# A change to a kernel

A Trainium2 kernel in raw Bass. Each change is traced through the code before it is run; then its result is given, and at the end why.

## The inputs

From the reference program:

~~~python
D_MODEL = 1024
BATCH = 1
SEQ = 512
DEPTH = 2
DEC_BATCH = 8
DEC_SEQ = 8
PAST_LEN = 512
PAGE_SIZE = 128
N_HEADS = 16
HEAD_DIM = D_MODEL // N_HEADS
N_A_LAYERS = DEPTH // 2
N_B_LAYERS = DEPTH - N_A_LAYERS
CONV_A_WIDTH = 31
FFN_CONV_WIDTH = 3
D_FF = ((8 * D_MODEL // 3 + 255) // 256) * 256
Q_BLOCK = 128
EPS = 1e-6
SB_BIAS_INIT = -7.0
kernel_name = 'yoco_conformer_stickbreak_decoder_step'
_drawn_inputs = setup_inputs
def setup_inputs(seed: int = 0) -> dict:
    key = jax.random.key(seed)
    ks = iter(jax.random.split(key, 40))
    def nrm(shape, scale):
        return jax.random.normal(next(ks), shape, jnp.float32) * scale
    def gain(shape):
        return 1.0 + nrm(shape, 0.05)
    n_pages = PAST_LEN // PAGE_SIZE
    n_used = DEC_BATCH * n_pages
    n_phys = n_used + n_used // 4
    page_table = jax.random.permutation(next(ks), n_phys)[:n_used].reshape(DEC_BATCH, n_pages).astype(jnp.int32)
    hd = N_HEADS * HEAD_DIM
    return {
        'x_prompt': nrm((BATCH, SEQ, D_MODEL), 1.0),
        'x_sample': nrm((DEC_BATCH, DEC_SEQ, D_MODEL), 1.0),
        'c_prompt': nrm((BATCH, D_MODEL), 1.0),
        'c_sample': nrm((DEC_BATCH, D_MODEL), 1.0),
        'state_conv_a': nrm((N_A_LAYERS, DEC_BATCH, CONV_A_WIDTH - 1, D_MODEL), 0.5),
        'state_ffn_conv': nrm((DEPTH, DEC_BATCH, FFN_CONV_WIDTH - 1, D_FF), 1.0),
        'cache_k': nrm((n_phys, PAGE_SIZE, N_HEADS, HEAD_DIM), 1.0),
        'cache_v': nrm((n_phys, PAGE_SIZE, N_HEADS, HEAD_DIM), 1.0),
        'page_table': page_table,
        'w_ada': nrm((DEPTH, D_MODEL, 6 * D_MODEL), D_MODEL ** -0.5),
        'b_ada': nrm((DEPTH, 6 * D_MODEL), 0.02),
        'g_pre_mix': gain((DEPTH, D_MODEL)),
        'g_post_mix': gain((DEPTH, D_MODEL)),
        'g_pre_ffn': gain((DEPTH, D_MODEL)),
        'g_post_ffn': gain((DEPTH, D_MODEL)),
        'w_a_in': nrm((N_A_LAYERS, D_MODEL, 2 * D_MODEL), D_MODEL ** -0.5),
        'w_a_dw': nrm((N_A_LAYERS, CONV_A_WIDTH, D_MODEL), CONV_A_WIDTH ** -0.5),
        'b_a_dw': nrm((N_A_LAYERS, D_MODEL), 0.02),
        'ln_a_g': gain((N_A_LAYERS, D_MODEL)),
        'ln_a_b': nrm((N_A_LAYERS, D_MODEL), 0.02),
        'w_a_out': nrm((N_A_LAYERS, D_MODEL, D_MODEL), D_MODEL ** -0.5),
        'g_kv': gain((D_MODEL,)),
        'w_kv': nrm((D_MODEL, 2 * hd), D_MODEL ** -0.5),
        'w_q': nrm((N_B_LAYERS, D_MODEL, hd), 0.5 * D_MODEL ** -0.5),
        'w_o': nrm((N_B_LAYERS, hd, D_MODEL), hd ** -0.5),
        'b_sb': SB_BIAS_INIT + nrm((N_B_LAYERS, N_HEADS), 0.1),
        'w_ffn_up': nrm((DEPTH, D_MODEL, 2 * D_FF), D_MODEL ** -0.5),
        'w_ffn_dw': nrm((DEPTH, FFN_CONV_WIDTH, D_FF), FFN_CONV_WIDTH ** -0.5),
        'b_ffn_dw': nrm((DEPTH, D_FF), 0.02),
        'w_ffn_down': nrm((DEPTH, D_FF, D_MODEL), D_FF ** -0.5),
    }
def setup_inputs(seed=0):
    import zlib
    import numpy as np
    out = dict(_drawn_inputs(seed))
    spreads = {}
    factors = {'ln_a_b': 3.499, 'b_ffn_dw': 5.696}
    for name, (base, spread) in spreads.items():
        noise = np.random.default_rng([zlib.crc32(name.encode()), seed]).standard_normal(out[name].shape)
        drawn = base * np.exp(spread * noise) if base else spread * noise
        out[name] = __import__('jax').numpy.asarray(drawn.astype(out[name].dtype))
    for name, factor in factors.items():
        out[name] = (out[name] * factor).astype(out[name].dtype)
    return out
~~~

## The kernel

This version passes the check below. Parts that the changes do not touch are left out, as marked.

~~~python
from collections import namedtuple
from contextlib import ExitStack
import numpy as np
import concourse.bass as bass
from concourse import mybir
F32 = mybir.dt.float32
F32R = mybir.dt.float32r
BF16 = mybir.dt.bfloat16
I32 = mybir.dt.int32
ALU = mybir.AluOpType
ACT = mybir.ActivationFunctionType
P = 128
D = 1024
C = D // P
TP = 512
NS, TS = 8, 8
TT = TP + NS * TS
HALF = TT // 2
HP = TP - HALF
NB = 1 + NS
# ... lines 21 to 26 left out
WA = 31
# ... lines 28 to 38 left out
for _name, _n in (("g_pre_mix", 2 * C), ("g_post_mix", 2 * C), ("g_pre_ffn", 2 * C), ("g_post_ffn", 2 * C),
                  ("b_a_dw", C), ("ln_a_g", C), ("ln_a_b", C), ("g_kv", C), ("w_a_dw", C * WA),
# ... lines 41 to 44 left out
ADA_TILES = 4
GROUP = ADA_TILES * 4
GROUPS = DEPTH * MODS // GROUP
PIECES = 2 * C
ADA_RING = 4
QUARTERS = 4
FIRST_CHUNKS = [q + C // 2 * j for q in range(QUARTERS) for j in range(2)]
HN = 3
CONSTS = 21
FIRST_CONSTS = 13
X_LOADS = 4
RING = 3
PE_TAPS = [0] * (C - 1) + [15]
POOL_TAPS = [9] * (C - 1) + [6]
DVE_TAPS = [WA - n - m for n, m in zip(PE_TAPS, POOL_TAPS)]
PRODS = 4
POOL_DONE = [sum(n - 1 for n in POOL_TAPS[:i]) for i in range(C + 1)]
PROD_READ = [POOL_DONE[i] + max(n, 1) for i in range(C) for n in range(POOL_TAPS[i])]
DIAG_TILE = 10
EARLY_TAPS = [13] + [9] * (C - 3) + [2, 0]
TURNS_FROM = [1] * (C - 1) + [3]
# ... lines 66 to 71 stand in the diff
GROUP_END = {5: 1, 9: 2, 13: 3}
LATE_PIECES = PIECES * 4
OWN_TILE = range(LATE_PIECES + ADA_RING, LATE_PIECES + ADA_RING + 7)
AGAIN_AT = ((4608, 3), (9216, 4), (13312, 5), (23040, 7), (27648, 7), (32768, 7))
OWN_AGAIN = range(OWN_TILE.stop + ADA_RING, OWN_TILE.stop + ADA_RING + 6)
RING_PIECES = [n for n in range(PIECES, PIECES * GROUPS) if n not in OWN_TILE and n not in OWN_AGAIN]
RING_AT = {n: r for r, n in enumerate(RING_PIECES)}
Block = namedtuple("Block", "phase layer unit half part k row pos")
def _blocks_in_order():
    out = [Block("a_in", 0, u, None, 0, C, u, u) for u in range(2 * C)]
    def halves(phase, row, order):
        for h in range(2):
            for pos, n in enumerate(order[h]):
# ... lines 85 to 107 left out
for _b, _bl in enumerate(BLOCKS):
# ... lines 109 to 113 left out
def _loads():
    load, first, slot, prior = [], [], [], []
    held, used = [None] * RING, [-RING + n for n in range(RING)]
    at = {}
    for b, bl in enumerate(BLOCKS):
        key = (bl.phase == "down", bl.row)
        kept = bl.phase in ("a_out", "o") and bl.pos >= RING or bl.phase == "v" and bl.pos == V_EARLY - 1
        if kept and key not in at:
            at[key] = len(first)
            first.append(b)
            slot.append(C if bl.phase == "v" else bl.pos)
            prior.append(b - (bl.pos + 1 if bl.phase == "v" else RING))
        elif not kept and key not in held:
            n = used.index(min(used))
            at[key] = len(first)
            first.append(b)
# ... lines 130 to 135 left out
    return load, first, slot, prior
# ... lines 137 to 181 left out
STEP = {key: o for o, key in enumerate(NORM_STEPS)}
# ... lines 183 to 185 left out
Chain = namedtuple("Chain", "r half norm ended y_stat scale square add x_stat norm_from tight")
# ... lines 187 to 202 left out
SUM_BANKS = (6, 7, 4, BANK[-3])
STATS = [(c, what) for c, ch in enumerate(CHAINS) for what in (("y", "x") if ch.norm is not None else ("y",))]
STAT_AT = {key: n for n, key in enumerate(STATS)}
SILU_AT = {2: (0,), 3: (1,), 4: (2, 3), 5: (4, 5), 6: (6, 7, 8)}
RS_OF = {(ch.norm, ch.half): STAT_AT[c, "x"] + 1 for c, ch in enumerate(CHAINS) if ch.norm is not None}
# ... lines 208 to 236 left out
def trunk_kernel(nc, x_in, c_in, par_in, b_sb_in, w_ada, w_k8, w_down, state_a, state_f,
                 cache_kt, cache_v, page_table, y_out, conv_a_p, conv_a_s, ffn_tails, k_out, v_out):
    with ExitStack() as ctx:
# ... lines 240 to 254 left out
        def sem(name):
            return ctx.enter_context(nc.semaphore(name))
        x = place("x", [P, C, TT])
# ... lines 258 to 263 left out
        h_hi = place("h_hi", [P, C, TT], F32R)
        h_lo = place("h_lo", [P, C, TT], F32R)
# ... lines 266 to 278 left out
        mask_new = place("mask_new", [P, NS * TS], BF16)
        eps_col = place("eps_col", [P, 1])
        rs = place("rs", [P, TT])
# ... lines 282 to 284 left out
        y = place("y", [P, C, TT])
        tri_at = [y_off, y_off + C * TT * 4]
        tri_f = place("tri_f", [P, P], at=tri_at)
        neg_ones_f = place("neg_ones_f", [P, P], at=tri_at)
        q_t = place("q_t", [P, PAIRS, TT], at=[y_off, y_off + C * TT * 4])
# ... lines 290 to 296 left out
        u_p = place("u_p", [P, C, WA - 1 + TP], at=(at := wide()))
# ... lines 298 to 303 left out
        u_s = place("u_s", [P, C, NS, WA - 1 + TS], at=at)
        ada_w = [place(f"ada_w{s}", [P, C * P], at=at) for s in range(ADA_RING)]
        last_at = [y_off + 2 * P * 4 * 2, y_off + C * TT * 4]
        ada_first = ada_w + ada_u
        ada_first += [place(f"ada_y{j}", [P, C * P], at=last_at) for j in range(4)]
        ada_first += [place(f"ada_s{j}", [P, C * P], at=[o, o + C * P * 4])
                      for j, o in enumerate((w_off + 2 * FH * P * 4, w_off + 5 * FH * P * 4))]
# ... lines 311 to 313 left out
        ada_again = [place(f"ada_g{j}", [P, C * P], at=[h_off + o, h_off + o + C * P * 4])
                     for j, (o, _) in enumerate(AGAIN_AT)]
        diag_more = place("diag_more", [P, PE_TAPS[-1] - DIAG_TILE, P], at=[h_off + 7 * C * P * 4, h_off + 9 * C * P * 4])
        two_eyes = place("two_eyes", [P, P], at=wide((C + 1 - RING) * 2 * C * P * 4))
        k_t = place("k_t", [P, PAIRS, TT], at=(at := wide()))
        v_n = place("v_n", [P, 5, D], at=at)
        att_new = place("att_new", [P, PAIRS, NS * TS], at=at)
# ... lines 321 to 328 left out
        hn_s = place("hn_s", [P, C, NS * TS], at=at)
        shared = at[0] - temp()[0]
        s_prod = place("s_prod", [P, NS, TS, WA], at=temp())
        h_first = place("h_first", [P, 2, TP], at=temp())
        tap_prod = [place(f"tap_prod{j}", [P, TP], at=temp(NS * TS * WA * 4 + j * TP * 4)) for j in range(PRODS - 1)]
        c_raw = place("c_raw", [P, C, NB], at=temp())
        sq = place("sq", [P, 2, TT], at=temp(4 * HALF * 4))
        sig = place("sig", [P, TT], at=(at := temp(shared)))
# ... lines 337 to 340 left out
        sq_ln = [place("sq_ln0", [P, TT], at=temp(shared)), place("sq_ln1", [P, TT], at=at)]
        x_first = place("x_first", [P, TT], at=temp(shared))
        g_pad = [place(f"g_pad{j}", [P, WF - 1 + HALF], at=(at if j else (at := temp(shared)))) for j in range(2)]
        g_seq = [place(f"g_seq{j}", [P, NS, WF - 1 + TS], at=at) for j in range(2)]
        v_part = place("v_part", [P, 512], at=temp(shared))
        h_dec = place("h_dec", [P, C, 2 * NS * TS], F32R, at=list(at))
# ... lines 347 to 362 left out
        sp_new = place("sp_new", [P, PAIRS, NS * TS], at=at)
# ... lines 364 to 373 left out
        att_st = place("att_st", [P, PAIRS, 2, TS], at=at)
        sp_st = place("sp_st", [P, PAIRS, 2, TS], at=at)
        o_seq = place("o_seq", [P, 2 * P], at=behind_raw(1))
        q_seq = place("q_seq", [P, PAIRS, 4 * TS], at=behind_raw(2))
        s_one, s_two = ((RING_SLOT[O_LOAD] + n) % RING for n in (1, 2))
        k_page += [place(f"k_page{2 + t}", [P, PAIRS * PAGE], at=ring_at(raw_off, (O_LOAD + 2 * t) % RING)) for t in range(2)]
        v_page = [place(f"v_page{t}", [P, D], at=ring_at(w_off, n))
                  for t, n in enumerate((s_one, s_two, RING + s_one, RING + s_two))]
# ... lines 382 to 386 left out
        STAT, MEAN_BANK, TAP_BANK = 2, (0, 3), 1
        def prm(name, index, count=1):
            return par[:, PAR[name] + index:PAR[name] + index + count]
        def seq(ap):
            return ap.rearrange("p (s t) -> p s t", s=NS)
        def seq_all(tile):
            return tile[:, :, TP:TT].rearrange("p c (s t) -> p c s t", s=NS)
        def by_seq(ap):
            return ap.unsqueeze(3).to_broadcast([P, C, NS, TS])
        s_x = [sem(f"x_in{j}") for j in range(X_LOADS)]
        s_c, s_par, s_bsb, s_pages, s_state = (
# ... lines 398 to 409 left out
            sem(f"first_seq_{n}") for n in ("step", "made", "rounded", "low_made"))
        first_copied, first_turned, first_ready, first_coef = (
            sem(f"first_{n}") for n in ("rows_copied", "rows_transposed", "mod_ready", "coefficients"))
        c_ready, ada_done, mod_ready, coef_ready = (
            sem(n) for n in ("c_silu", "ada_piece_done", "mod_ready", "coefficients"))
        mod_copied, mod_turned = sem("mod_rows_copied"), sem("mod_transposed")
        diag_made, taps_pe = sem("tap_diagonals_made"), sem("pe_taps_added")
        prod_made, pool_tap, conv_summed = sem("tap_product_made"), sem("pool_tap_added"), sem("conv_sums_added")
        sq_ready, sq_used, a_stat, a_rs = (sem(n) for n in ("sq_ready", "sq_summed", "ln_sum_done", "ln_scales"))
        a_ln = sem("ln_logarithm")
        ysq_ready, y_acc = sem("y_squared"), sem("y_sq_added")
        stat_done, ln_done, rs_ready = sem("stat_done"), sem("stat_logarithm"), sem("rs_ready")
        y_seq_scaled, y_normed, x_ready = sem("y_seq_scaled"), sem("y_normed"), sem("x_ready")
# ... lines 423 to 428 stand in the diff
        edge_put, tail_saved = sem("gate_edge_put"), sem("tail_saved")
        prod_done, act_hi_done, act_ready = sem("prod_done"), sem("act_hi_done"), sem("act_ready")
        v_act, v_dve = sem("v_read_act"), sem("v_read_dve")
        conv_stored, tails_stored, kv_stored, x_stored = (
            sem(n) for n in ("conv_stored", "tails_stored", "kv_stored", "x_stored"))
        bias_row, eyes_made = sem("bias_row_summed"), sem("two_identities_made")
        dec_joined = sem("decode_parts_joined")
        v_summed, v_new = sem("v_new_halves_summed"), sem("v_new_copied")
        buffers_free, new_step = sem("attention_buffers_free"), sem("new_step")
        k_in, v_in = ([sem(f"{n}_page_in{s}") for s in range(PAGES)] for n in "kv")
        k_used, q_staged, new_staged = (sem(n) for n in ("k_pages_used", "q_seq_staged", "att_new_staged"))
        z_done, exped, capped, lned, sp_done, suffixed, att_done, av_done = (
            sem(n) for n in ("z_done", "exp_done", "exp_capped", "ln_done", "softplus_done", "suffix_added",
# ... lines 442 to 457 left out
        def quarter(first, whole, q):
            return (first, q + 1) if q < QUARTERS - 1 else (whole, 1)
# ... lines 460 to 469 left out
        def _(sp):
# ... lines 471 to 489 left out
            def weights(n):
                bl = BLOCKS[LOAD_FIRST[n]]
                src = w_down if bl.phase == "down" else w_k8
                if n >= RING:
                    sp.wait_ge(s_lo, n - RING + 1)
                sp.dma_start(raw[n % RING][:, 0:bl.k * P], src[bl.row]).then_inc(w_in[n % RING], 16)
# ... lines 496 to 501 left out
            sp.dma_start(u_s[:], state_a).then_inc(s_state, 16)
# ... lines 503 to 540 left out
        def _(pe):
# ... lines 542 to 545 left out
            def norm_wait(norm, kb, h):
                pe.wait_ge(h_ready, STEP[norm, kb, h] + 1)
            def both_halves(b, kbs=range(C)):
# ... lines 549 to 552 left out
                for kb in kbs:
                    for n, (w, v) in enumerate(((w_hi, h_hi), (w_hi, h_lo), (w_lo, h_hi))):
# ... lines 555 to 581 left out
            def stat_matmuls(src, start, stop):
                for b in range(2):
                    mm = pe.matmul(ps[:, 2 * STAT + b, 0:HALF], lhsT=mean_w[:], rhs=src[:, b * HALF:(b + 1) * HALF],
# ... lines 585 to 595 left out
            def chain_stats(b):
                for c, ch in enumerate(CHAINS):
# ... lines 598 to 687 left out
            def mean_sum(n, h):
                if n == 0:
                    pe.wait_ge(pair_free[h], C)
                if n < C - 1:
                    pe.wait_ge(conv_summed, n + 1)
                else:
                    pe.wait_ge(taps, TAP_DONE[n])
                if h:
                    pe.wait_ge(conv_seq, n + 1)
                mm = pe.matmul(ps[:, MEAN_BANK[h], 0:HALF], lhsT=mean_w[:], rhs=y[:, n, h * HALF:(h + 1) * HALF],
                               start=(n == 0), stop=(n == C - 1))
                if n == C - 1:
                    mm.then_inc(a_stat, 1)
            piece = LATE_PIECES
            def late_pieces(count):
                nonlocal piece
                for n in range(piece, piece + count):
                    ada_piece(n)
                piece += count
            def square_sum(h, p):
                pe.wait_ge(sq_ready, h * (C // 2) + p + 1)
                pair = two(sq_ln[p % 2][:])
                for j in range(2):
                    mm = pe.matmul(ps[:, 2 * STAT + h, 0:HALF], lhsT=mean_w[:], rhs=pair[:, j, :],
                                   start=(p + j == 0), stop=(p == C // 2 - 1 and j == 1))
                mm.then_inc(sq_used, 1)
            late_pieces(ADA_RING)
            conv_taps(C - 1)
            late_pieces(len(OWN_TILE))
            for n in range(C - 1):
                mean_sum(n, 0)
                mean_sum(n, 1)
            mean_sum(C - 1, 0)
            late_pieces(ADA_RING)
            for p in range(C // 2):
                square_sum(0, p)
            mean_sum(C - 1, 1)
            late_pieces(len(OWN_AGAIN))
            def next_block(b):
                bl = BLOCKS[b]
                ready = None
                if bl.phase in ("a_out", "k", "q") and bl.pos == 0:
                    ready = lambda kb: norm_wait(NORM_OF[bl.phase], kb, bl.half)
                elif bl.phase == "up" and bl.pos == 0:
                    ready = lambda kb: norm_wait(5 if bl.layer else 2, kb, bl.half)
                elif bl.phase == "down" and bl.pos == 0:
                    ready = lambda kb: pe.wait_ge(act_ready, (2 * bl.layer + bl.half) * FC + bl.part * FH + kb + 1)
                before = [c for c, ch in enumerate(CHAINS) if ch.norm in (2, 5) and not ch.half and b - ch.ended == ch.x_stat + 1]
                if before:
                    one_half(b, ready, kbs=range(X_STAT_CHUNKS))
                    x_stat(before[0])
                    one_half(b, kbs=range(X_STAT_CHUNKS, C))
# ... lines 740 to 772 left out
            def v_block(n, tiles):
                b = V0 + n
                pe.wait_ge(s_lo, LOAD[b] + 1)
                for j in range(2):
# ... lines 777 to 779 left out
                    for t in tiles:
# ... lines 781 to 784 left out
                        for q, (a, w) in enumerate(((h_hi, w_hi), (h_lo, w_hi), (h_hi, w_lo))):
# ... lines 786 to 788 left out
                if 4 in tiles:
# ... lines 790 to 792 left out
                    for j in range(2):
                        for q, w in enumerate((w_hi, w_lo)):
# ... lines 795 to 910 left out
            def turn_output(i):
                pe.wait_ge(seq_o_copied, i + 1)
                columns = ident_f[:].rearrange("p (j a b) -> p j a b", a=2, b=2 * TS)
# ... lines 914 to 917 left out
            def new_scores():
                for b in (Q1 + C - 2, Q1 + C - 1):
                    pe.wait_ge(bank_free[BANK[b]], DRAINED[b])
                for p in range(PAIRS):
                    for j in range(2):
                        r = slice(HD * j, HD * j + HD)
                        mm = pe.matmul(ps[r, 7, p * 64:(p + 1) * 64], lhsT=k_t[r, p, TP:TT], rhs=q_t[r, p, TP:TT],
# ... lines 925 to 927 left out
                for j in range(2):
                    r = slice(HD * j, HD * j + HD)
                    pe.matmul(ps[r, 7, :], lhsT=one_row[0:1, 0:64],
                              rhs=bsb[0:1, j:HEADS:2].unsqueeze(2).to_broadcast([1, PAIRS, 64]),
                              start=False, stop=True, skip_group_check=True)
                for j in range(2):
                    r = slice(HD * j, HD * j + HD)
                    mm = pe.matmul(ps[r, 7, :], lhsT=ident[0:64, 0:64],
                                   rhs=mask_new[0:64, :].unsqueeze(1).to_broadcast([64, PAIRS, 64]),
# ... lines 937 to 1017 left out
        def _(act):
# ... lines 1019 to 1040 left out
            def h_step(norm, n, h):
# ... lines 1042 to 1049 left out
                if n is None:
                    act.activation(h_hi[:, :, TP:TT], hn_s[:], ACT.Copy).then_inc(h_hi_ready, 1)
# ... lines 1052 to 1059 left out
            def silu_step(n, h):
                o = STEP[1, n, h]
                act.wait_ge(hn_made, o + 1)
                act.activation(hn[o % HN][:], hn[o % HN][:], ACT.Silu, bias=prm("ln_a_b", n), scale=prm("ln_a_g", n))\
# ... lines 1064 to 1069 left out
            def first_seq_round(q):
                act.wait_ge(first_seq_made, q + 1)
                act.activation(pair_of(h_hi, q)[:, :, TP:TT], pair_of(hn_s, q), ACT.Copy).then_inc(first_seq_hi, 1)
# ... lines 1073 to 1092 left out
            act.wait_ge(s_par, 16)
            for q in range(QUARTERS):
                h_step(0, q, None)
                h_step(0, q + C // 2, None)
                first_seq_round(q)
                if q == 0:
                    split(0)
                    split(1)
                if q < QUARTERS - 1:
                    first_copy(q + 1)
            split(2)
            def seq_products(i, taps_of):
                if taps_of.start == 0:
# ... lines 1106 to 1111 stand in the diff
                        ins = act.activation(out, src, ACT.Identity, bias=prm("b_a_dw", i), scale=w)
                    else:
                        ins = act.activation(out, src, ACT.Copy, scale=w)
                if taps_of.stop == WA:
                    ins.then_inc(seq_made, 1)
            def tap_products(i, part):
                if part.start == 0:
                    act.wait_ge(pair_free[1], i + 1)
                for n in part:
                    k, g = PE_TAPS[i] + n, sum(POOL_TAPS[:i]) + n
                    if g >= PRODS:
                        act.wait_ge(pool_tap, PROD_READ[g - PRODS])
                    act.activation(tap_prod[g % PRODS][:], u_p[:, i, k:k + TP], ACT.Copy, scale=prm("w_a_dw", i * WA + k))\
                        .then_inc(prod_made, 1)
            act.wait_ge(s_state, 16)
            for i in range(C):
# ... lines 1128 to 1134 left out
                if i in range(1, 6):
                    for k in range(2 * i - 2, 2 * i):
                        act.activation(diag[:, k, :], ident[:], ACT.Copy, scale=prm("w_a_dw", (C - 1) * WA + k))\
                            .then_inc(diag_made, 1)
                if i:
                    tap_products(i - 1, range(0, 4))
                    seq_products(i - 1, range(0, 10))
                    tap_products(i - 1, range(4, 6))
                split_ahead(2 * i + 1)
                if i == C - 1:
                    act.wait_ge(gemm_done, 2 * C)
                    for k in range(DIAG_TILE, PE_TAPS[i]):
                        act.activation(diag_more[:, k - DIAG_TILE, :], ident[:], ACT.Copy, scale=prm("w_a_dw", i * WA + k))\
                            .then_inc(diag_made, 1)
                if i:
                    seq_products(i - 1, range(10, 20))
# ... lines 1151 to 1161 stand in the diff
                act.wait_ge(conv_centred, q + 1)
                if q >= 2:
                    act.wait_ge(sq_used, q - 1)
                act.activation(two(sq_ln[p % 2][:]), y[:, 2 * p:2 * p + 2, lo:hi], ACT.Square).then_inc(sq_ready, 1)
            def ln_scale(h):
                lo, hi = half_cols(h)
                if h:
                    act.preload_act_table_set(LN_EXP)
                act.wait_ge(sq_used, (h + 1) * (C // 2))
                act.activation(rs[:, lo:hi], ps[:, 2 * STAT + h, 0:HALF], ACT.Ln, bias=eps_col[:, 0:1]).then_inc(a_ln, 1)
                act.wait_ge(a_ln, 2 + h)
                act.activation(rs[:, lo:hi], rs[:, lo:hi], ACT.Exp, scale=-0.5).then_inc(a_rs, 1)
            def ln_silu(n, h):
# ... lines 1175 to 1206 left out
            def chain_steps(b):
                for c, ch in enumerate(CHAINS):
# ... lines 1209 to 1223 left out
            def drain_y(b):
# ... lines 1225 to 1236 left out
                ins = act.activation(y[:, n, lo:hi], bank[:, 0:hi - lo], ACT.Copy, scale=g_mod[r % 2][:, n, 0:1])
                if bl.half:
                    ins = act.activation(y[:, n, TP:TT], bank[:, HP:HALF], ACT.Copy)
                ins.then_inc(bank_free[BANK[b]], 1)
            def drain_gate(b):
# ... lines 1242 to 1249 left out
                else:
                    act.activation(g_pad[g % 2][:, 2:2 + HP], bank[:, 0:HP], ACT.Copy)
                    act.activation(g_seq[g % 2][:, :, 2:2 + TS], seq(bank[:, HP:HALF]), ACT.Copy)
                if g > 0:
                    act.wait_ge(gelu_done, g)
                act.activation(cv[:], bank, ACT.Identity, bias=prm("b_ffn_dw", f), scale=prm("w_ffn_dw", f * WF + 2))\
# ... lines 1256 to 1399 left out
            for p in range(SUM_PAIRS):
                act.wait_ge(out_summed, p + 1)
                for n in (2 * p, 2 * p + 1):
                    ins = act.activation(x[:, n, lo:hi], ps[:, SUM_BANKS[n], 0:HALF], ACT.Copy)
                ins.then_inc(out_copied, 1)
        @block.vector
        def _(dve):
# ... lines 1407 to 1415 left out
            def gain_of(name, l):
                return par[:, PAR[name] + l * C:PAR[name] + (l + 1) * C].unsqueeze(2).to_broadcast([P, C, NB])
            def scale_coef(j, l, at, gain):
                dve.scalar_tensor_tensor(out=a_mod[j][:], in0=mod[:, l, at:at + C, :], scalar=1.0, in1=gain_of(gain, l),
                                         op0=ALU.add, op1=ALU.mult).then_inc(coef_ready, 1)
            def gate_coef(j, l, at, gain):
                dve.tensor_tensor(g_mod[j][:], mod[:, l, at:at + C, :], gain_of(gain, l), ALU.mult)\
                    .then_inc(coef_ready, 1)
            def bias_mod(g):
                b = par[:, PAR["b_ada"] + g * GROUP:PAR["b_ada"] + (g + 1) * GROUP].rearrange("p (t q) -> p t q", q=4)\
                    .unsqueeze(3).to_broadcast([P, ADA_TILES, 4, NB])
                out = mod[:].rearrange("p l c b -> p (l c b)")[:, g * GROUP * NB:(g + 1) * GROUP * NB]\
                    .rearrange("p (t q b) -> p t q b", q=4, b=NB)
                src = ps[:, 6 if g >= GROUPS - 2 else 7, 0:GROUP * NB].rearrange("p (q t b) -> p t q b", q=4, b=NB)
                dve.wait_ge(mod_turned, g + 1)
                dve.tensor_tensor(out, src, b, ALU.add).then_inc(mod_ready, 1)
            COEF = {0: (0, 1), 2: (1, 3), 4: (0, 5), 5: (1, 7)}
            def norm_make(norm, n, h):
# ... lines 1434 to 1437 left out
                if n is None:
# ... lines 1439 to 1441 left out
                    dve.tensor_tensor(hn_s[:], x[:, :, TP:TT], rs[:, TP:TT].unsqueeze(1).to_broadcast([P, C, TT - TP]),
                                      ALU.mult).then_inc(hn_seq, 1)
                    dve.wait_ge(hn_seq, k + 1)
                    dve.tensor_tensor(t, t, by_seq(a[:, :, 1:NB]), ALU.mult).then_inc(hn_seq, 1)
                    dve.wait_ge(hn_seq, k + 2)
                    dve.tensor_tensor(t, t, by_seq(mod[:, layer, at:at + C, 1:NB]), ALU.add).then_inc(hn_made, 1)
# ... lines 1448 to 1450 left out
                if o >= HN:
                    dve.wait_ge(h_ready, o - HN + 1)
                if norm == 1:
                    dve.wait_ge(a_rs, 2 + h)
                    dve.tensor_tensor(out, y[:, n, lo:hi], rs[:, lo:hi], ALU.mult).then_inc(hn_made, 1)
                else:
                    scalar = prm("g_kv", n) if norm == 3 else a[:, n, 0:1]
                    dve.scalar_tensor_tensor(out=out, in0=x[:, n, lo:hi], scalar=scalar, in1=rs[:, lo:hi],
                                             op0=ALU.mult, op1=ALU.mult).then_inc(hn_made, 1)
            def norm_low(norm, n, h):
                o = STEP[norm, n, h]
                dve.wait_ge(h_hi_ready, o + 1)
                if n is None:
                    dve.tensor_tensor(h_lo[:, :, TP:TT], hn_s[:], h_hi[:, :, TP:TT].bitcast(F32), ALU.subtract)\
                        .then_inc(h_ready, 1)
                    return
                lo, hi = half_cols(h) if norm in (1, 3) else prompt_cols(h)
                out, high, src = h_lo[:, n, lo:hi], h_hi[:, n, lo:hi].bitcast(F32), hn[o % HN][:, 0:hi - lo]
                if norm in (1, 3):
                    dve.tensor_tensor(out, src, high, ALU.subtract).then_inc(h_ready, 1)
                else:
                    layer, at = SHIFT[norm]
                    dve.scalar_tensor_tensor(out=out, in0=src, scalar=mod[:, layer, at + n, 0:1], in1=high,
                                             op0=ALU.add, op1=ALU.subtract).then_inc(h_ready, 1)
            for n in range(1, C):
# ... lines 1476 to 1478 left out
                dve.tensor_tensor(x_first[:], x_first[:], sq[:, n % 2, :], ALU.add).then_inc(first_acc, 1)
# ... lines 1480 to 1482 left out
            def first_mod(q):
                b = pair_of(par[:, PAR["b_ada"]:PAR["b_ada"] + C], q), pair_of(par[:, PAR["b_ada"] + C:PAR["b_ada"] + 2 * C], q)
                src = ps[:, 2 * STAT + q % 2, 0:ADA_TILES * NB].rearrange("p (t b) -> p t b", b=NB)
                shift, scale = (pair_of(mod[:, 0, j * C:(j + 1) * C], q) for j in range(2))
                dve.wait_ge(*quarter(first_turned, mod_turned, q))
                dve.tensor_tensor(shift, src[:, 0:2], b[0].unsqueeze(2).to_broadcast([P, 2, NB]), ALU.add)
                dve.tensor_tensor(scale, src[:, 2:4], b[1].unsqueeze(2).to_broadcast([P, 2, NB]), ALU.add)\
                    .then_inc(quarter(first_ready, mod_ready, q)[0], 1)
                dve.wait_ge(*quarter(first_ready, mod_ready, q))
                dve.scalar_tensor_tensor(out=pair_of(a_mod[0], q), in0=scale, scalar=1.0,
                                         in1=pair_of(gain_of("g_pre_mix", 0), q), op0=ALU.add, op1=ALU.mult)\
                    .then_inc(quarter(first_coef, coef_ready, q)[0], 1)
            def first_make(n):
                q, o = n % (C // 2), STEP[0, n, None]
                if o >= 2:
                    dve.wait_ge(h_ready, o - 1)
                dve.wait_ge(*quarter(first_coef, coef_ready, q))
                dve.scalar_tensor_tensor(out=h_first[:, n // (C // 2), :], in0=x[:, n, 0:TP], scalar=a_mod[0][:, n, 0:1],
                                         in1=rs[:, 0:TP], op0=ALU.mult, op1=ALU.mult).then_inc(hn_made, 1)
            def first_low(n):
                dve.wait_ge(h_hi_ready, STEP[0, n, None] + 1)
                dve.scalar_tensor_tensor(out=h_lo[:, n, 0:TP], in0=h_first[:, n // (C // 2), :], scalar=mod[:, 0, n, 0:1],
                                         in1=h_hi[:, n, 0:TP].bitcast(F32), op0=ALU.add, op1=ALU.subtract)\
                    .then_inc(h_ready, 1)
# ... lines 1507 to 1518 left out
            def tap(i, n):
                g, k, turn = TAP_DONE[i - 1] if i else 0, PE_TAPS[i] + POOL_TAPS[i] + n, TURNS_FROM[i]
                odd = n >= turn and (n - turn) % 2 == 0
                out = ps[:, 4 + odd, :]
                if n >= DVE_TAPS[i]:
                    dve.wait_ge(taps, g + n)
                    if i < C - 1:
                        dve.tensor_tensor(tap_sum[:], ps[:, 5, :], tap_sum[:], ALU.add).then_inc(taps, 1)
                    elif n == DVE_TAPS[i]:
                        dve.wait_ge(pool_tap, POOL_DONE[i + 1])
                        dve.tensor_tensor(y[:, i, 0:TP], ps[:, 4, :], y[:, i, 0:TP], ALU.add).then_inc(taps, 1)
                    else:
                        dve.tensor_tensor(y[:, i, 0:TP], ps[:, 5, :], y[:, i, 0:TP], ALU.add).then_inc(taps, 1)
# ... lines 1532 to 1538 left out
                if n == 0:
                    ins = dve.tensor_scalar(out, u_p[:, i, k:k + TP], prm("w_a_dw", i * WA + k), prm("b_a_dw", i),
                                            ALU.mult, ALU.add)
                elif n == turn and not PE_TAPS[i]:
                    ins = dve.tensor_scalar(out, u_p[:, i, k:k + TP], prm("w_a_dw", i * WA + k), None, ALU.mult)
                else:
# ... lines 1545 to 1551 left out
                    ins = dve.scalar_tensor_tensor(out=to, in0=u_p[:, i, k:k + TP], scalar=prm("w_a_dw", i * WA + k),
                                                   in1=ps[:, TAP_BANK, :] if n == turn else out,
                                                   op0=ALU.mult, op1=ALU.add)
                ins.then_inc(taps, 1)
            def early_taps(i, part):
                if part.start == 0:
                    dve.wait_ge(pair_free[1], i + 1)
                for n in part:
                    tap(i, n)
            def late_taps(i, part):
                for n in part:
                    tap(i, n)
            def seq_conv(i):
# ... lines 1565 to 1570 stand in the diff
                parts = ((u_p[:, i, WA - 1:WA - 1 + HALF], ps[:, 2, 0:HALF], sig[:, 0:HALF]),
                         (u_p[:, i, WA - 1 + HALF:WA - 1 + TP], ps[:, 3, 0:HP], sig[:, HALF:TP]),
                         (u_s[:, i, :, WA - 1:WA - 1 + TS], seq(ps[:, 3, HP:HALF]), seq(sig[:, TP:TT])))
                for out, a, b in parts:
                    ins = dve.tensor_tensor(out, a, b, ALU.mult)
                ins.then_inc(pair_free[1], 1)
            dve.wait_ge(pads_ready, 2)
            dve.wait_ge(s_state, 16)
            glu(0)
            split_ahead(0)
            split_ahead(1)
            for i in range(1, C):
                early, made = EARLY_TAPS[i - 1], DVE_STEPS[i - 1]
                ahead = early if i == 1 else min(early, 4)
                early_taps(i - 1, range(0, ahead))
                early_taps(i - 1, range(ahead, early))
                if 2 * i - 1 in GROUP_END:
# ... lines 1588 to 1594 stand in the diff
            scale_coef(1, 0, 4 * C, "g_pre_ffn")
            gate_coef(1, 0, 5 * C, "g_post_ffn")
            scale_coef(0, 1, C, "g_pre_mix")
            dve.wait_ge(taps, TAP_DONE[C - 1])
            def centre(h, p):
                lo, hi = half_cols(h)
                dve.wait_ge(a_stat, 2 + h)
                t = y[:, 2 * p:2 * p + 2, lo:hi]
                dve.tensor_tensor(t, t, ps[:, MEAN_BANK[h], 0:HALF].unsqueeze(1).to_broadcast([P, 2, HALF]), ALU.subtract)\
# ... lines 1604 to 1610 stand in the diff
            for p in range(2):
                centre(1, p)
            dve.wait_ge(conv_centred, C // 2)
            for n in range(C + 2):
                if n < C:
                    norm_make(1, n, 0)
                if n == 2:
                    for p in range(2, C // 2):
                        centre(1, p)
                if n >= 2:
                    if n == 2:
                        dve.wait_ge(ada_done, OWN_TILE.stop)
                    if n == 4:
                        dve.wait_ge(ada_done, OWN_AGAIN.stop)
                    norm_low(1, n - 2, 0)
            def drain_y(b):
                bl = BLOCKS[b]
                m, n = y_number(bl)[1], bl.pos
                if n:
# ... lines 1630 to 1632 left out
                    dve.tensor_tensor(y_sum[bl.half][:], y_sum[bl.half][:], y_sq[n % 2][:], ALU.add).then_inc(y_acc, 1)
            def scale_seq(c):
# ... lines 1635 to 1637 left out
                dve.tensor_tensor(seq_all(y), seq_all(y), by_seq(g_mod[ch.r % 2][:, :, 1:NB]), ALU.mult)\
                    .then_inc(y_seq_scaled, 1)
            def scale_pair(c, p):
# ... lines 1641 to 1648 left out
                dve.tensor_tensor(t, t, rs[:, lo:hi].unsqueeze(1).to_broadcast([P, 2, HALF]), ALU.mult).then_inc(y_normed, 1)
# ... lines 1650 to 1652 left out
                dve.tensor_tensor(x[:, 2 * p:2 * p + 2, lo:hi], x[:, 2 * p:2 * p + 2, lo:hi], t, ALU.add)\
                    .then_inc(x_ready, 1)
            def add_pair(c, p):
# ... lines 1656 to 1660 left out
                if p < C // 2:
                    spare = CHAINS[c].tight and p == 2
                    dve.tensor_tensor(x_sum[:], x_sum[:], (x_sq_spare if spare else x_sq)[:], ALU.add).then_inc(x_acc, 1)
                else:
                    dve.tensor_tensor(x_sum[:, 0, :], x_sum[:, 0, :], x_sum[:, 1, :], ALU.add).then_inc(x_acc, 1)
            def chain_steps(b):
                for c, ch in enumerate(CHAINS):
# ... lines 1668 to 1675 left out
                    for p in range(1, C // 2 + 1):
                        if at == ch.add[p - 1]:
# ... lines 1678 to 1691 left out
            def gate_conv(b):
# ... lines 1693 to 1698 left out
                for j in (1, 0):
                    w, signal = prm("w_ffn_dw", f * WF + j), cv_tap if j else conv_done
                    parts = [(cv[:, 0:np_], pad[:, j:j + np_])]
                    if bl.half:
                        parts.append((seq(cv[:, HP:HALF]), sq_pad[:, :, j:j + TS]))
                    if j == 0:
                        dve.wait_ge(cv_tap, g + 1)
                    for out, src in parts:
                        ins = dve.scalar_tensor_tensor(out=out, in0=src, scalar=w, in1=out, op0=ALU.mult, op1=ALU.add)
                    ins.then_inc(signal, 1)
            def gated(b):
# ... lines 1710 to 1713 left out
                dve.tensor_tensor(prod[:], ge[:], val[:], ALU.mult).then_inc(prod_done, 1)
# ... lines 1715 to 1769 left out
            def softplus(j, i):
                dve.wait_ge(lned, 2 * i + (j + 1))
                dve.scalar_tensor_tensor(out=att[j][:], in0=z_cols(j), scalar=bsb[:, 2 * i + j:2 * i + j + 1],
                                         in1=att[j][:], op0=ALU.add, op1=ALU.max).then_inc(sp_done, 1)
# ... lines 1774 to 1779 left out
            def seq_o(i):
                dve.wait_ge(seq_o_turned, i + 1)
                for lo in range(2):
                    if lo:
                        dve.wait_ge(seq_hi_done, i + 1)
                    for j in range(2):
                        r = slice(HD * j, HD * j + HD)
                        src = ps[r, 7, 256:384].rearrange("p (a t h q) -> p t a h q", a=2, h=2, q=TS)[:, :, :, j]
                        hi, low = (h[r, :, TP + i * TS:TP + (i + 1) * TS].rearrange("p (t a) q -> p t a q", a=2)
                                   for h in (h_hi, h_lo))
                        if lo:
                            ins = dve.tensor_tensor(low, src, hi.bitcast(F32), ALU.subtract)
                        else:
                            ins = dve.tensor_copy(hi, src)
                    ins.then_inc(seq_bank_free if lo else seq_hi_done, 1)
# ... lines 1795 to 1803 left out
            def seq_max(i):
# ... lines 1805 to 1809 left out
                for c in range(PAGES - 1, 0, -1):
                    dve.wait_ge(seq_later, PAGES * (i + 1) - c)
                    dve.tensor_tensor(z_seq[:, (c - 1) * P:c * P], z_seq[:, c * P:(c + 1) * P], att_s[:, c * P:(c + 1) * P], ALU.add)\
                        .then_inc(seq_later, 1)
            dve.wait_ge(s_const, CONSTS)
            dve.tensor_reduce(out=bsb_row[:], in_=bsb_sel[:], axis=mybir.AxisListType.X, op=ALU.add).then_inc(bias_row, 1)
# ... lines 1816 to 1863 left out
        def _(pool):
# ... lines 1865 to 1887 left out
            for n, (base, cm, pattern) in enumerate(((-1, -1, [[TS, NS], [1, TS]]), (0, 1, [[-TS, NS], [0, TS]]),
                                                     (TS - 1, -1, [[TS, NS], [0, TS]]))):
# ... lines 1890 to 1895 left out
            pool.tensor_tensor(hn_s[:], x[:, :, TP:TT], rs[:, TP:TT].unsqueeze(1).to_broadcast([P, C, TT - TP]),
                               ALU.mult).then_inc(first_seq, 1)
            for q in range(QUARTERS):
                t = pair_of(hn_s, q).rearrange("p c (s t) -> p c s t", s=NS)
                scale, shift = (pair_of(m, q)[:, :, 1:NB].unsqueeze(3).to_broadcast([P, 2, NS, TS])
                                for m in (a_mod[0], mod[:, 0, 0:C]))
                pool.wait_ge(*quarter(first_coef, coef_ready, q))
                pool.wait_ge(first_seq, 1 + q)
                pool.tensor_tensor(t, t, scale, ALU.mult).then_inc(first_seq, 1)
                pool.wait_ge(first_seq, 2 + q)
                pool.tensor_tensor(t, t, shift, ALU.add).then_inc(first_seq_made, 1)
                pool.wait_ge(first_seq_hi, q + 1)
                pool.tensor_tensor(pair_of(h_lo, q)[:, :, TP:TT], pair_of(hn_s, q), pair_of(h_hi, q)[:, :, TP:TT].bitcast(F32),
                                   ALU.subtract).then_inc(first_seq_low, 1)
            pool.dma_start(bsb[:], b_sb_in.partition_broadcast(P)).then_inc(s_bsb, 16)
# ... lines 1911 to 1916 stand in the diff
                    pool.wait_ge(s_hi, n + 1)
                    pool.wait_ge(s_lo, n)
                    pool.tensor_tensor(w_lo[s][:, 0:C * P], raw[n % RING][:, 0:C * P], w_hi[s][:, 0:C * P].bitcast(F32),
                                       ALU.subtract).then_inc(s_lo, 1)
            for i in range(C):
                out = y[:, i, 0:TP]
                for n in range(1, POOL_TAPS[i]):
                    if n == 3 and i < C - 1:
                        split_ahead(2 * i + 2)
                    if n == 7 and i < C - 2:
                        split_ahead(2 * i + 3)
                    g = sum(POOL_TAPS[:i]) + n
                    pool.wait_ge(prod_made, g + 1)
                    if n > 1:
                        pool.wait_ge(pool_tap, POOL_DONE[i] + n - 1)
                    pool.tensor_tensor(out, tap_prod[(g - 1) % PRODS][:] if n == 1 else out, tap_prod[g % PRODS][:], ALU.add)\
                        .then_inc(pool_tap, 1)
                    if i and n == LATE_SUM:
                        pool.wait_ge(taps, TAP_DONE[i - 1])
                        pool.tensor_tensor(y[:, i - 1, 0:TP], y[:, i - 1, 0:TP], tap_sum[:], ALU.add).then_inc(conv_summed, 1)
            pool.wait_ge(pair_free[1], C)
            pool.dma_start(conv_a_p, u_p[:, :, TP:TP + WA - 1]).then_inc(conv_stored, 16)
            pool.dma_start(conv_a_s, u_s[:]).then_inc(conv_stored, 16)
# ... lines 1940 to 1943 left out
            pool.affine_select(out=bsb_sel[:], in_=bsb_sel[:], compare_op=ALU.is_ge, fill=0.0, base=0,
                               pattern=[[-TS, HEADS]], channel_multiplier=1).then_inc(s_const, 1)
            pool.wait_ge(s_const, 20)
            pool.affine_select(out=bsb_sel[:], in_=bsb_sel[:], compare_op=ALU.is_ge, fill=0.0, base=TS - 1,
                               pattern=[[TS, HEADS]], channel_multiplier=-1).then_inc(s_const, 1)
# ... lines 1949 to 1958 left out
            def second_half(layer):
# ... lines 1960 to 1966 left out
                def save_tail(i):
# ... lines 1968 to 1971 left out
                    pool.tensor_copy(tails[:, i, 2:].rearrange("p (s t) -> p s t", t=2), g_seq[j][:, :, TS:TS + 2])\
# ... lines 1973 to 1995 left out
            for g in range(C // 2):
                pair = slice(2 * g, 2 * g + 2)
                pool.wait_ge(h_ready, STEP[3, 2 * g + 1, 1] + 1)
                for j, part in enumerate((h_hi, h_lo)):
                    pool.tensor_copy(h_dec[:, pair, 64 * j:64 * j + 64], part[:, pair, TP:TT]).then_inc(dec_joined, 1)
# ... lines 2001 to 2004 left out
            pool.dma_start(v_out[TP:TT], v_n[0:TT - TP, 4, :]).then_inc(kv_stored, 16)
# ... lines 2006 to 2009 left out
            pool.wait_ge(h_ready, STEP[4, C - 1, 1] + 1)
# ... lines 2011 to 2017 left out
            def stage_q(i):
                for j in range(2):
                    r = slice(HD * j, HD * j + HD)
                    for a in range(2):
                        at = 2 * TS * a + TS * j
                        pool.tensor_copy(q_seq[r, a:PAIRS:2, at:at + TS], q_t[r, a:PAIRS:2, TP + i * TS:TP + (i + 1) * TS])\
                            .then_inc(q_staged, 1)
            def stage_new(dst, src, i):
                for j in range(2):
                    r = slice(HD * j, HD * j + HD)
                    pool.tensor_copy(dst[r, :, j, :], src[r, :, i * TS:(i + 1) * TS]).then_inc(new_staged, 1)
# ... lines 2029 to 2056 left out
_OUTS = [("y_t", (P, C, TT)), ("conv_a_p", (P, C, WA - 1)), ("conv_a_s", (P, C, NS, WA - 1 + TS)),
         ("ffn_tails", (DEPTH, P, FC, 2 * NB)), ("k_t", (P, PAIRS, TT)), ("v", (TT, D))]
# ... lines 2059 to 2063 left out
def kernel(**inputs):
# ... lines 2065 to 2067 left out
    tokens = np.concatenate([v["x_prompt"].reshape(TP, D), v["x_sample"].reshape(NS * TS, D)])
    c_rows = np.concatenate([v["c_prompt"], v["c_sample"]])
    par = np.concatenate(
        [_features(v[n]).reshape(P, -1) for n in ("g_pre_mix", "g_post_mix", "g_pre_ffn", "g_post_ffn", "b_a_dw",
                                                  "ln_a_g", "ln_a_b")]
        + [_features(v["g_kv"]).reshape(P, -1),
           _features(v["w_a_dw"][0]).transpose(0, 2, 1).reshape(P, -1),
# ... lines 2075 to 2091 left out
    first = v["w_ada"][0][:, 0:GROUP * P].reshape(4, 2, P, ADA_TILES, QUARTERS, P)
    w_ada[0:PIECES] = first.transpose(4, 0, 2, 1, 3, 5).reshape(PIECES, P, C * P)
    arrays = {
# ... lines 2095 to 2101 left out
        "state_a": np.pad(_features(v["state_conv_a"][0]).transpose(0, 3, 1, 2), ((0, 0), (0, 0), (0, 0), (0, TS))),
# ... lines 2103 to 2116 left out
    y = y.transpose(2, 1, 0).reshape(TT, D)
    k = k.transpose(2, 1, 0).reshape(TT, HEADS, HD)
    val = val.reshape(TT, HEADS, HD)
    ca_p = ca_p.transpose(2, 1, 0).reshape(1, 1, WA - 1, D)
    ca_s = ca_s[:, :, :, TS:].transpose(2, 3, 1, 0).reshape(1, NS, WA - 1, D)
    tails = tails.reshape(DEPTH, P, FC, NB, 2).transpose(0, 3, 4, 2, 1).reshape(DEPTH, NB, 2, FF)
    return (y[:TP].reshape(1, TP, D), y[TP:].reshape(NS, TS, D), ca_p, ca_s, tails[:, :1], tails[:, 1:],
            k[:TP].reshape(1, TP, HEADS, HD), val[:TP].reshape(1, TP, HEADS, HD),
            k[TP:].reshape(NS, TS, HEADS, HD), val[TP:].reshape(NS, TS, HEADS, HD))
~~~

## The check

Each version is built for the chip and then run in the instruction-level simulator with its race detector on. The run must end, and the outputs must be finite and agree with the reference within bounds. A version can fail by a data race, a semaphore race, a deadlock, NaN or inf, wrong values, a read of memory that it has not written, or a refusal by the build. The simulator fills memory that was never written with NaN and refuses most reads of bytes that still belong to an earlier tile. The race detector takes semaphore waits and drains, with what follows from them, as order. Queue order serves between TensorE's matmuls and transposes, except in the row-tile case below; on another engine it does not order a compute instruction's write after an earlier compute instruction's read, whatever the distance. It also counts as data races, when nothing orders them, two engines on one PSUM bank and 32-partition quadrant, reads included; two matmuls from different row tiles of one tiling mode into one bank and quadrant; and two Pool instructions in which different Q7 cores both read or both write the same 16 partitions, the cores being counted from each operand's start partition. A wait on an engine's compute instruction covers its earlier compute instructions. Most reads of SBUF or PSUM bytes last written under another tensor's name are refused, padding included.

## Change 1, to the kernel above

~~~diff
--- before.py
+++ after.py
@@ -66,6 +66,7 @@
 DVE_STEPS = [n + 1 for n in DVE_TAPS[:-1]] + [DVE_TAPS[-1] + 2]
 TAP_DONE = [sum(DVE_STEPS[:i + 1]) for i in range(C)]
 LATE_SUM = 5
+STATE_STEPS = WA - 1 + 5
 PE_SUMS = [sum(n > 0 for n in PE_TAPS[:i + 1]) for i in range(C)]
 DIAGS = [sum(PE_TAPS[:i + 1]) for i in range(C)]
 BEFORE_BLOCK = [0] * 2 + [4] * 12 + [0] * 2
@@ -423,6 +424,7 @@
         xsq_ready, x_acc = sem("x_squared"), sem("x_sq_added")
         hn_made, hn_seq, silu_made, h_hi_ready, h_ready = (
             sem(n) for n in ("hn_made", "hn_seq_step", "silu_made", "h_hi_ready", "h_ready"))
+        state_tap, new_tap = sem("last_state_taps"), sem("last_new_taps")
         taps, conv_seq, conv_centred, pads_ready = (
             sem(n) for n in ("taps_added", "seq_taps_added", "conv_centred", "pads_zeroed"))
         cv_tap, conv_done, gelu_done = sem("cv_tap"), sem("conv_done"), sem("gelu_done")
@@ -1106,6 +1108,8 @@
                     act.wait_ge(pair_free[1], i + 1)
                     if i:
                         act.wait_ge(conv_seq, i)
+                    else:
+                        act.wait_ge(state_tap, STATE_STEPS)
                 for k in taps_of:
                     out, src, w = s_prod[:, :, :, k], u_s[:, i, :, k:k + TS], prm("w_a_dw", i * WA + k)
                     if k == 0:
@@ -1151,11 +1155,7 @@
                     tap_products(i - 1, range(6, 8))
                     seq_products(i - 1, range(20, WA))
                     tap_products(i - 1, range(8, POOL_TAPS[i - 1]))
-            tap_products(C - 1, range(0, 4))
-            for n in range(4, POOL_TAPS[C - 1]):
-                seq_products(C - 1, range(4 * (n - 4), 4 * (n - 3)))
-                tap_products(C - 1, range(n, n + 1))
-            seq_products(C - 1, range(4 * (POOL_TAPS[C - 1] - 4), WA))
+            tap_products(C - 1, range(0, POOL_TAPS[C - 1]))
             def ln_square(h, p):
                 q = h * (C // 2) + p
                 lo, hi = half_cols(h)
@@ -1565,6 +1565,17 @@
                 dve.wait_ge(seq_made, i + 1)
                 dve.tensor_reduce(out=seq(y[:, i, TP:TT]), in_=s_prod[:], axis=mybir.AxisListType.X, op=ALU.add)\
                     .then_inc(conv_seq, 1)
+            def new_taps(i):
+                old = seq(y[:, i, TP:TT])
+                dve.wait_ge(state_tap, STATE_STEPS)
+                for n, k in enumerate(range(WA - 1, WA - 1 - TS, -1)):
+                    first = WA - 1 - k
+                    if n:
+                        dve.wait_ge(new_tap, n)
+                    ins = dve.scalar_tensor_tensor(out=old[:, :, first:TS], in0=u_s[:, i, :, WA - 1:WA - 1 + TS - first],
+                                                   scalar=prm("w_a_dw", i * WA + k), in1=old[:, :, first:TS],
+                                                   op0=ALU.mult, op1=ALU.add)
+                    ins.then_inc(conv_seq if n == TS - 1 else new_tap, 1)
             def glu(i):
                 dve.wait_ge(pair_free[0], i + 1)
                 dve.wait_ge(gemm_done, 2 * i + 2)
@@ -1588,7 +1599,8 @@
                     bias_mod(GROUP_END[2 * i - 1])
                 glu(i)
                 late_taps(i - 1, range(early, made))
-                seq_conv(i - 1)
+                if i < C - 1:
+                    seq_conv(i - 1)
             early_taps(C - 1, range(0, DVE_STEPS[C - 1]))
             dve.wait_ge(mod_ready, GROUPS - 2)
             gate_coef(0, 0, 2 * C, "g_post_mix")
@@ -1604,7 +1616,8 @@
                     .then_inc(conv_centred, 1)
             for p in range(C // 2):
                 centre(0, p)
-            seq_conv(C - 1)
+            seq_conv(C - 2)
+            new_taps(C - 1)
             dve.wait_ge(s_lo, NEXT_LOADS[2 * C - 1][0])
             split_ahead(2 * C - 1)
             dve.wait_ge(conv_seq, C)
@@ -1911,6 +1924,19 @@
             pool.dma_start(pages[:], page_table).then_inc(s_pages, 16)
             pool.wait_ge(ada_done, PIECES)
             pool.memset(u_p[:, :, 0:WA - 1], 0.0).then_inc(pads_ready, 1)
+            pool.wait_ge(s_state, 16)
+            pool.wait_ge(h_ready, C)
+            for k in range(WA - 1):
+                src, w = u_s[:, C - 1, :, k:k + TS], prm("w_a_dw", (C - 1) * WA + k)
+                if k == 0:
+                    ins = pool.tensor_scalar(s_prod[:, :, :, k], src, w, prm("b_a_dw", C - 1), ALU.mult, ALU.add)
+                else:
+                    ins = pool.tensor_scalar(s_prod[:, :, :, k], src, w, None, ALU.mult)
+                ins.then_inc(state_tap, 1)
+            for n, (width, other) in enumerate(((15, 15), (7, 8), (4, 4), (2, 2), (1, 1))):
+                pool.wait_ge(state_tap, WA - 1 + n)
+                out = s_prod[:, :, :, 0:width] if width > 1 else seq(y[:, C - 1, TP:TT]).unsqueeze(3)
+                pool.tensor_tensor(out, s_prod[:, :, :, 0:width], s_prod[:, :, :, other:other + width], ALU.add)                    .then_inc(state_tap, 1)
             def split_ahead(b):
                 for n in NEXT_LOADS.get(b, ()):
                     s = SLOT[n]
~~~

### Trace

1. The diff, hunk by hunk.
   - `STATE_STEPS = WA - 1 + 5`, which is 35.
   - Two semaphores are added, `state_tap` and `new_tap`.
   - ACT `seq_products`: for channel 0 the start gains a wait `state_tap >= 35`.
   - ACT tail: the `seq_products(C - 1, ...)` calls go, leaving `tap_products(C - 1, range(0, POOL_TAPS[C - 1]))`.
   - DVE: new `new_taps(i)` updates `y[:, i, TP:TT]` from `u_s`, eight times.
   - DVE loop: `seq_conv(i - 1)` now runs only for `i < C - 1`.
   - DVE after `centre(0, p)`: `seq_conv(C - 1)` becomes `seq_conv(C - 2)` and `new_taps(C - 1)`.
   - Pool: 30 products of channel 7 into `s_prod`, then five tree sums, the last into `y[:, 7, TP:TT]`.

2. Counts of `state_tap`. The 30 products give 30. The tree waits for 30, 31, 32, 33, 34 and each sum adds one, ending at 35. `STATE_STEPS` is 35, so the target can be reached.

3. Is the tree complete? Widths: 0:15 gets 15:30, leaving 15 terms. Then 0:7 gets 8:15, and index 7 stays untouched, leaving 8. Then 0:4 gets 4:8, 0:2 gets 2:4, and the last sum adds index 0 and index 1. Every product is counted once, and the bias enters at `k == 0`. Each in-place sum reads and writes the same element positions, and the wait before it covers the earlier writes.

4. Do the new taps complete the convolution? Output t needs `u_s[t + k]` times w[k]. The state part sees positions 30 to 37 as zero, because the host pads `state_a` with TS zeros and `sp.dma_start(u_s[:], state_a)` loads them. In `new_taps`, k=30 has first=0 and adds positions 30:38 to outputs 0:8. k=27 has first=3 and adds 30:35 to outputs 3:8. k=23 has first=7 and adds 30:31 to output 7. The last of the eight raises `conv_seq`, the other seven raise `new_tap`, and the waits run 1 to 7. The arithmetic is right.

5. Can `glu(7)` overwrite `u_s[:, 7, :, 30:38]` while Pool still reads it? DVE reaches `glu(7)` only after `seq_conv(0)`, which needs `seq_made >= 1`. ACT gives that after its wait on `state_tap >= 35`. That chain orders the write after Pool's reads.

6. Is `s_prod` free when Pool writes it? It shares `temp()` with `h_first` (4096 bytes), `c_raw` and `sq`. Pool waits `h_ready >= 8`, and the eight `first_low` calls are the increments that follow the last reads of `h_first`; ACT's reads come before `h_hi_ready`. `c_raw` and `sq` feed work that precedes the first coefficients and `rs`, so they lie before these calls. ACT's own first write of `s_prod` waits for 35. The later readers and writers go through `conv_seq`.

7. Is `y[:, 7, TP:TT]` free? It lies at bytes 18176 to 18432 of y. The fourth `ada_y` tile covers 14336 to 18432. Pool has passed `wait_ge(ada_done, PIECES)` already, which orders the reads of the first 16 pieces by PE. DVE later waits `state_tap >= 35` before touching those columns. Operand legality: both Pool ops are SBUF to SBUF with `[P, 1]` pointer scalars, and no PSUM is involved.

8. Can Pool's new block stall the start? It waits for `s_state` and for DVE's `first_low`. DVE needs ACT's rounding, ACT needs `first_seq_made`, and Pool finishes that loop before this block. ACT's `tap_products(0, range(0, 4))` needs no `pool_tap`. The printed lines hold no cycle here.

9. Counts of `seq_made`: ACT now makes channels 0 to 6, so it ends at 7. `seq_conv(6)` waits for 7, which arrives: `seq_products(6, 0:10)` waits `conv_seq >= 6`, which `seq_conv(5)` gives at i=6 in the DVE loop.

10. Who waits for `conv_seq >= 7`, now that `seq_conv(6)` has moved? PE's queue reads:
    - `for n in range(C - 1): mean_sum(n, 0); mean_sum(n, 1)`
    - `mean_sum(C - 1, 0)`

    Inside, `if h: pe.wait_ge(conv_seq, n + 1)`. First trip, `mean_sum(0, 1)` waits for 1, given by `seq_conv(0)`. Middle trip, `mean_sum(3, 1)` waits for 4, given in the DVE loop. Last trip, `mean_sum(6, 1)` waits for 7.

11. Where does DVE now give 7? The loop over i=1..7 runs `seq_conv(0)` to `seq_conv(5)`, because i=7 is skipped, so the count stands at 6. DVE then goes through `early_taps`, the coefficients, and `centre(0, 0)`, whose line is `dve.wait_ge(a_stat, 2 + h)`, that is 2. Only after four `centre(0, p)` comes `seq_conv(C - 2)`.

12. Who raises `a_stat` to 2? `mean_sum` raises it only at `n == C - 1`. `centre(1, p)` waits for 3, and `mean_sum(7, 0)` and `mean_sum(7, 1)` are the two increments for h=0 and h=1, on top of one from before. The parallel waits `a_ln >= 2 + h` and `a_rs >= 2 + h` show the same offset of one. So 2 comes from `mean_sum(7, 0)`, which stands behind `mean_sum(6, 1)` on PE.

13. The cycle: PE holds at `conv_seq >= 7`; DVE holds at `a_stat >= 2`; each increment lies behind the other's wait. Can another instruction supply either? `conv_seq` is raised by `seq_conv` and `new_taps` only, both on DVE, and the closing wait `conv_seq >= C` fits exactly eight increments. Before the change, the seventh came at i=7 in the loop, and only channel 7 followed `centre(0, p)`; PE needs that one at `mean_sum(7, 1)`, after `mean_sum(7, 0)`. The move of channel 6 breaks the order.

14. Weighing. The sums, counts and overlays of the new Pool work hold as far as printed. The PE and DVE cycle does not depend on timing and is met on every schedule, before `new_taps` starts. The run is expected to stop with PE at `mean_sum(6, 1)` and DVE at `centre(0, 0)`.

Verdict before the run: it deadlocks (chance of passing: 3 in 100).

### Result

The version deadlocked.

~~~text
DeadlockException: Deadlock detected!
simulate(): machine quiescent with 54 timeline(s) still parked — deadlock:
  core 0 I-13502: parked on SemWait { wait: SyncWait { sync_type: semaphore, id: 196, ant_name: Some("conv_centred"), wait_mode: sem_ge_imm, wait_value: Some(1), wait_reg: None }, receive_overhead_ns: 8 }
  core 0 I-17042: parked on SemWait { wait: SyncWait { sync_type: semaphore, id: 174, ant_name: Some("ln_sum_done"), wait_mode: sem_ge_imm, wait_value: Some(2), wait_reg: None }, receive_overhead_ns: 7 }
[cut]
~~~

## Trying a fix

Steps 10 to 13 found this fault: `ln_sum_done` parked at 2 is `a_stat` at `centre(0, 0)`, and `conv_centred` parked at 1 waits behind it. A repair can raise `conv_seq` to 7 before `centre`; after `early_taps` keeps the deferral. The message is cut.

~~~diff
--- before.py
+++ after.py
@@ -1603,4 +1603,5 @@
                     seq_conv(i - 1)
             early_taps(C - 1, range(0, DVE_STEPS[C - 1]))
+            seq_conv(C - 2)
             dve.wait_ge(mod_ready, GROUPS - 2)
             gate_coef(0, 0, 2 * C, "g_post_mix")
@@ -1617,5 +1618,4 @@
             for p in range(C // 2):
                 centre(0, p)
-            seq_conv(C - 2)
             new_taps(C - 1)
             dve.wait_ge(s_lo, NEXT_LOADS[2 * C - 1][0])
~~~

`seq_conv(6)` needs `seq_made` 7 from ACT, which needs only `conv_seq` 6. Its seventh increment then releases `mean_sum(6, 1)`, `mean_sum(7, 0)` and `centre(0, 0)`; `new_taps(7)` supplies the eighth. The failing run already reached `centre` with six, so the taps do not need the seventh. The remaining risk is an overlay or ordering fault around `s_prod` or `y` that the deadlock hid; it looks small. Chance of passing: 85 in 100.

The patched version passed the check.

The run confirms that the deadlock is gone and shows no second fault; the patched version was not run on a chip. The patch cures the fault. It gives up only the deferral of channel 6's sum past `centre(0, p)`. The loop at i = 7 was another place. In the forecast, "needs only `conv_seq` 6" is too narrow: `act.wait_ge(pair_free[1], i + 1)` also asks for 7.

## Why change 1 failed

The deciding rule, that a wait whose every possible increment lies behind it in a cycle is never met, comes from the code. In the passing kernel the same PE lines were safe because `seq_conv(6)` ran in the loop at i = 7, before any `centre`. A chip would be harmed too (not run): the Trainium skill's hang-debugging page lists unsatisfiable semaphore waits as a cause of hangs.

The trace in hindsight. The verdict was right, and by the true cause; steps 10 to 13 decided it. The offset in step 12, "on top of one from before", rested on left-out lines and the parallel waits; the message's parked wait shows only that the count was still below 2, which fits at most one increment from before. Step 7 has a slip that did not touch the verdict: only the `tensor_scalar` products take `[P, 1]` pointer scalars; the `tensor_tensor` sums take none. The exclusion of earlier tenants in steps 6 and 7 also leaned on lines not printed in full. The patched version keeps the Pool products, the tree sums and `new_taps` unchanged, so its pass settles for the checker the doubts of steps 2 to 8 about counts, overlays and values. The PE stop in step 14 is not named in the visible message.

To carry over. When a change moves a semaphore's increment later on one engine, find every wait for that count on other engines and check what they raise behind it. Here the moved `conv_seq` increment fell behind a DVE wait that PE could answer only after receiving it.
